# A change to a kernel

A Trainium2 kernel in raw Bass. Each change is traced through the code before it is run; then its result is given, and at the end why.

## The inputs

From the reference program:

~~~python
D_MODEL = 1024
BATCH = 1
SEQ = 128
DEPTH = 1
DEC_BATCH = 1
DEC_SEQ = 256
PAST_LEN = 128
GRID_W = 64
D_S5 = 3 * D_MODEL // 4
S5_GROUP = 16
S5_GROUPS = D_S5 // S5_GROUP
S5_STATE = 64
N_DIR = 2
DT_MIN = 1e-3
DT_MAX = 1e-1
D_FNET = D_MODEL - D_S5
FNET_GROUPS = 4
FNET_GROUP = D_FNET // FNET_GROUPS
N_BRANCH = 2
D_IN = D_S5 + D_FNET + N_BRANCH * D_MODEL
N_EXPERTS = 64
TOP_K = 6
N_EXPERT_GROUPS = 8
TOPK_GROUPS = 4
D_EXPERT = D_MODEL // 4
D_SHARED = D_MODEL // 4
ROUTED_SCALE = 2.5
N_MOD = 6
EPS = 1e-6
kernel_name = "s5_fnet_moe_prefix_diffusion_step"
~~~

The reference program's inputs, by name, type and shape:

~~~text
x_prompt: float32 [1, 128, 1024]
x_sample: float32 [1, 256, 1024]
state_s5_re: float32 [1, 1, 2, 48, 64]
state_s5_im: float32 [1, 1, 2, 48, 64]
c: float32 [1, 1024]
c_ctx: float32 [1024]
w_ada: float32 [1, 1024, 6144]
b_ada: float32 [1, 6144]
norm1_g: float32 [1, 1024]
norm2_g: float32 [1, 1024]
w_in: float32 [1, 1024, 3072]
lam_re: float32 [1, 2, 48, 64]
lam_im: float32 [1, 2, 48, 64]
log_dt: float32 [1, 2, 48]
b_re: float32 [1, 2, 48, 64, 16]
b_im: float32 [1, 2, 48, 64, 16]
c_re: float32 [1, 2, 48, 16, 64]
c_im: float32 [1, 2, 48, 16, 64]
d_skip: float32 [1, 768]
w_glu: float32 [1, 768, 768]
w_proj_s5: float32 [1, 768, 1024]
w_proj_f: float32 [1, 256, 1024]
w_out: float32 [1, 1024, 1024]
w_router: float32 [1, 1024, 64]
router_bias: float32 [1, 64]
w1: float32 [1, 64, 1024, 256]
w3: float32 [1, 64, 1024, 256]
w2: float32 [1, 64, 256, 1024]
ws1: float32 [1, 1024, 256]
ws3: float32 [1, 1024, 256]
ws2: float32 [1, 256, 1024]
final_norm_g: float32 [1024]
~~~

## The kernel

This version passes the check below. Parts that the changes do not touch are left out, as marked.

~~~python
from contextlib import ExitStack
import numpy as np
import concourse.bass as bass
from concourse import mybir
F32 = mybir.dt.float32
F32R = mybir.dt.float32r
I32 = mybir.dt.int32
ALU = mybir.AluOpType
ACT = mybir.ActivationFunctionType
AX_X = mybir.AxisListType.X
P = 128
D = 1024
CTX, LAT = 128, 256
TOK = CTX + LAT
NT = TOK // P
GRID_W = 64
KC = D // P
DS = 768
FT = DS // P
DF = 256
G, GH, NS = 48, 16, 64
Q = G // 2
DQ = 2 * Q
LC = 8
NC = TOK // LC
# ... lines 26 to 31 left out
N_UNITS, UNITS_SB = 15, 12
# ... lines 33 to 73 left out
def placed():
    flat = [r for batch in ROUNDS for r in batch]
    user, count, table = [None] * N_UNITS, [0] * N_UNITS, {}
# ... lines 77 to 101 left out
def shape_constants():
    p = np.arange(P)
    k = np.zeros((P, N_CONST), np.float32)
    k[:, C_ID:C_ID + P] = np.eye(P)
    k[:, C_TRI:C_TRI + P] = p[:, None] < p[None, :]
    k[:, C_ONE:C_ONE + P] = 1.0
    k[:, C_IOTA:C_IOTA + 64] = np.arange(64)
    k[:, C_M16:C_M16 + GH] = (p[:, None] % GH) == np.arange(GH)
    k[:, C_PAR:C_PAR + 32] = (p[:, None] // NS) == (np.arange(32) // GH)
    k[:, C_LOW:C_LOW + 64] = (np.arange(8)[:, None] > np.arange(8)[None, :]).reshape(-1)
    f = np.zeros((P, N_DFT))
    def dft(n):
        a = 2 * np.pi * (np.outer(np.arange(n), np.arange(n)) % n) / n
        return np.cos(a) / np.sqrt(n), np.sin(a) / np.sqrt(n)
    c, s = dft(CTX)
    f[:, F_CTX:F_CTX + 256] = np.concatenate([c, s], 1)
    c, s = dft(LAT)
    f[:, F_LAT:F_LAT + 1024] = np.concatenate([c, s], 1).reshape(2, P, 512).transpose(1, 0, 2).reshape(P, 1024)
    c, s = dft(64)
    f[:, F_BC:F_BC + P] = np.kron(np.eye(2), c)
    f[:, F_BS:F_BS + P] = -np.kron(np.eye(2), s)
    quarter = D // 4
    omega = (1.0 / (10000.0 ** (np.arange(quarter, dtype=np.float32) / quarter))).astype(np.float32)
    def emb(pos):
        a = pos.astype(np.float32)[:, None] * omega
        return np.concatenate([np.sin(a), np.cos(a)], -1)
    t = np.arange(LAT)
    pos = np.concatenate([emb(t // GRID_W), emb(t % GRID_W)], -1).astype(np.float32)
    o = np.zeros((P, N_ORDER), np.float32)
    o[:, O_POS:O_POS + E] = RANK
    blocks = [(place, b) for batch in ROUNDS for r in batch for _, w, place in r for b in range(w // SB)]
    o[:, O_BLK:O_BLK + NBK] = [RANK[place] for place, _ in blocks]
    o[:, O_OFF:O_OFF + NBK] = [SB * b for _, b in blocks]
# ... lines 135 to 141 stand in the diff
    states = lambda a: a.reshape(2, Q, 2, NS).transpose(2, 3, 0, 1).reshape(P, DQ)
    steps = np.repeat(v("log_dt")[0].reshape(2, Q, 2).transpose(2, 0, 1).reshape(2, 1, DQ), NS, axis=1).reshape(P, DQ)
    inner = lambda a: a.reshape(P, KC)
    par = [states(v("lam_re")[0]), states(v("lam_im")[0]), steps, inner(v("c_ctx")), inner(v("c")), inner(v("norm1_g")),
           inner(v("norm2_g")), v("d_skip").reshape(FT, P).T, states(v("state_s5_re")[0, 0]), states(v("state_s5_im")[0, 0])]
# ... lines 147 to 152 stand in the diff
            return ctx.enter_context(nc.semaphore(name))
        bank = [ctx.enter_context(nc.psum_tensor(f"bank{n}", [P, 512], F32)) for n in range(8)]
# ... lines 155 to 160 left out
        o_V, o_K, o_S, o_Z, o_ch = region(6144), region(1440), region(768), region(768), region(576)
        o_W, o_H, o_U, o_T, o_X, o_Y = region(10240), region(3072), region(2304), region(2048), region(3072), region(768)
# ... lines 163 to 165 left out
        def at(base, n, rows=slice(0, P)):
            return sb[rows, base:base + n] if base < o_W else early[rows, base - o_W:base - o_W + n]
        const = at(o_const, N_CONST)
        ident = const[:, C_ID:C_ID + P]
# ... lines 170 to 175 stand in the diff
        A1, A2, A4, A8 = powers
        UQ = Q // 2
        BP = at(o_A, 6144).rearrange("p (u r n s h) -> p u r n s h", u=2, r=2, n=UQ, h=GH)
# ... lines 179 to 187 stand in the diff
        Srev = at(o_S, 768).rearrange("p (b r n k) -> p b r n k", b=2, r=2, n=4)
        BT_first = at(o_B + 6144, 6144).rearrange("p (s q r n) -> p s q r n", s=12, q=2, r=2)
        BT_later = at(o_T, 2048).rearrange("p (s q r n) -> p s q r n", s=4, q=2, r=2)
# ... lines 191 to 193 left out
        dve_step, n_step = sem("dve_step"), [0]
# ... lines 195 to 198 left out
        items = ada_items[0:KC + 1] + [("in", 0, c) for c in range(4)] + ada_items[KC + 1:] + [("gate", 0, n) for n in range(8)]
        slot_of = [n % 8 for n in range(KC + 1)] + [1, 2, 3, 4] + [(5, 6, 7, 0)[n % 4] for n in range(2 * (KC + 1))] + [
            n % 5 for n in range(8)]
        where = {it: n for n, it in enumerate(items)}
        ring_in = [sem(f"ring_in{n}") for n in range(8)]
# ... lines 204 to 220 stand in the diff
        cond = misc[:, 0:16].rearrange("p (r c) -> p r c", r=2)
        g1n, g2n, dsk = misc[:, 16:24], misc[:, 24:32], misc[:, 32:38]
        gs1 = misc[:, 38:54].rearrange("p (r c) -> p r c", r=2)
# ... lines 224 to 230 stand in the diff
        CT = at(o_S, 1536).rearrange("p (r n h) -> p r n h", r=2, h=GH)
# ... lines 232 to 238 stand in the diff
        ada_sb = [at(o_K + 720, 512), at(o_K + 720, 512), at(o_X, 512)]
        fin = misc[:, 128:224].rearrange("p (r n) -> p r n", r=2)
        fin_rows = [at(o_ch + P * r, P, slice(0, DQ)) for r in range(2)]
        t1, t2 = [misc[:, 224 + 96 * k:320 + 96 * k].rearrange("p (r n) -> p r n", r=2) for k in range(2)]
        h0 = misc[:, 416:512].rearrange("p (r n) -> p r n", r=2)
        w_glu = at(o_W, FT * DS).rearrange("p (k n) -> p k n", k=FT)
        w_p5 = at(o_W + FT * DS, 5 * D).rearrange("p (k n) -> p k n", k=5)
# ... lines 246 to 252 stand in the diff
        Y_BANKS = ((6, 1), (3, 2))
        def y_place(f, q4, a):
            b = (q4 + a) % 2
# ... lines 256 to 264 stand in the diff
            def load(n):
                kind, b, c = items[n]
                before = [items[m] for m in range(n) if slot_of[m] == slot_of[n]]
                if before and before[-1][0] == "ada":
                    sp.wait_ge(ring_used, ada_items.index(before[-1]) + 1)
                elif before and before[-1][0] == "in":
                    sp.wait_ge(z_mm, NT)
                elif before:
                    sp.wait_ge(gl_mm, 2 * before[-1][2] + 2)
                dst = ring[slot_of[n]]
                if kind == "ada" and c < KC:
                    src = i["w_ada"][0].rearrange("(p c) n -> p c n", c=KC)[:, c, 2048 * b:2048 * (b + 1)]
                elif kind == "ada":
# ... lines 278 to 284 stand in the diff
                sp.dma_start(dst, src).then_inc(ring_in[slot_of[n]], 16)
            def x_tile(j):
                src = i["x_prompt"][0] if j == 0 else i["x_sample"][0, (j - 1) * P:j * P, :]
                sp.dma_start(xbuf[j], src).then_inc(s_x[j], 16)
            sp.dma_start(at(o_K, 3 * DQ), i["p_states"][:, PAR_S5:PAR_S5 + 3 * DQ]).then_inc(s_rows, 16)
            sp.dma_start(misc[:, 0:38], i["p_states"][:, PAR_MISC:PAR_MISC + 38]).then_inc(s_cond, 16)
# ... lines 291 to 305 stand in the diff
            sp.wait_ge(gl_mm, 16)
            sp.dma_start(w_glu, i["w_glu"][0].rearrange("(k p) n -> p k n", p=P)).then_inc(glu_in, 16)
            sp.dma_start(w_p5, i["w_proj_s5"][0, 0:5 * P, :].rearrange("(k p) n -> p k n", p=P)).then_inc(p5_in, 16)
            sp.wait_ge(fin_row, 2)
            sp.dma_start(o["st_re"][0, 0].rearrange("d (q a) n -> (d q) (a n)", a=2), fin_rows[0]
                         ).then_inc(dram_out, 16)
            sp.dma_start(o["st_im"][0, 0].rearrange("d (q a) n -> (d q) (a n)", a=2), fin_rows[1]
# ... lines 313 to 318 stand in the diff
            act.wait_ge(s_rows, 16)
            nc.scalar.activation(DT, LD, ACT.Exp).then_inc(prm_act, 1)
            act.wait_ge(prm_dve, 1)
            nc.scalar.activation(MG, XRE, ACT.Exp).then_inc(prm_act, 1)
            act.wait_ge(prm_dve, 2)
            nc.scalar.activation(SN, RR, ACT.Sin).then_inc(prm_act, 1)
            nc.scalar.activation(SH, RH, ACT.Sin).then_inc(prm_act, 1)
# ... lines 326 to 338 stand in the diff
                    nc.scalar.activation(hT[:, 4 * h:4 * h + 4, j * P:(j + 1) * P],
                                         bank[1 + 2 * j + h][:, :].rearrange("p (c t) -> p c t", c=4), ACT.Copy).then_inc(xT_ok, 1)
            def ada_rows(b):
                act.wait_ge(ring_used, (KC + 1) * (b + 1))
                nc.scalar.activation(ada_sb[b], bank[ada_bank[b]][:, :], ACT.Copy).then_inc(ada_row, 1)
                act.wait_ge(ada_row, b + 1)
                for j in range(4):
                    n = 2048 * b + 512 * j
# ... lines 347 to 363 stand in the diff
                                     ).then_inc(bt_ok, 1)
            def sum_cols(n):
                _, d, q = GROUPS[n]
                act.wait_ge(v_mm, n + 1)
# ... lines 368 to 370 left out
                ins.then_inc(v_ok, 1)
            def kernel_cols(f):
                act.wait_ge(kk_mm, f + 1)
# ... lines 374 to 393 stand in the diff
            for r in range(2):
                for a in range(2):
# ... lines 396 to 427 stand in the diff
                    table_rows(n + 1)
                sum_cols(n)
# ... lines 430 to 432 left out
            act.wait_ge(cp_first, 4)
            for j in range(NT):
                act.wait_ge(z_mm, j + 1)
                nc.scalar.activation(Z[:, j, :], mid_bank("z", j)[:, 0:DF], ACT.Copy).then_inc(z_ok, 1)
            ada_rows(2)
            act.wait_ge(ada_out, 192)
            def stored_kernels(f):
                for half in range(2):
                    act.wait_ge(t_T, 2 * f + half + 1)
                    nc.scalar.activation(Tt[:, f % 2, :, 4 * half:4 * half + 4, :].rearrange("p g t h -> p t g h"),
                                         bank[4 + half][:, :].rearrange("p (t g h) -> p t g h", t=4, h=GH), ACT.Copy).then_inc(t_ok, 1)
# ... lines 444 to 453 left out
            act.wait_ge(cp_ok, 1)
            act.wait_ge(fin_T, 1)
            for r in range(2):
                nc.scalar.activation(fin_rows[r], bank[2][0:DQ, r * P:(r + 1) * P],
                                     ACT.Copy).then_inc(fin_row, 1)
            act.wait_ge(scan_ok, 2)
            for f in range(FT):
                if f >= 2:
                    act.wait_ge(y_mm, f - 1)
                nc.scalar.activation(Srev[:, f % 2], Sin[:, :, Q + 4 * f:Q + 4 * f + 4, ::-1], ACT.Copy).then_inc(srev_ok, 1)
# ... lines 464 to 467 left out
            gelu(FT - 2)
            gelu(FT - 1)
# ... lines 470 to 480 stand in the diff
                pe.wait_ge(ring_in[slot_of[n]], 16 * (slot_of[:n].count(slot_of[n]) + 1))
                return ring[slot_of[n]]
            def ada(n0, n1):
                for _, b, c in ada_items[n0:n1]:
                    w = arrived(("ada", b, c))
                    for j in range(4):
                        lhs = csil[:, c, :] if c < KC else const[0:1, C_ONE:C_ONE + 32]
                        rhs = w[:, 512 * j:512 * j + 512] if c < KC else w[0:1, 512 * j:512 * j + 512]
                        ins = nc.tensor.matmul(bank[ada_bank[b]][32 * j:32 * j + 32, :], lhs, rhs, start=c == KC, stop=c == KC - 1)
                    ins.then_inc(ring_used, 1)
            def mid_free(kind, n):
                at_ = MID.index((kind, n))
                if at_ >= 2:
                    before, m = MID[at_ - 2]
                    pe.wait_ge(dict(u=u_ok, kk=kk_ok, z=z_ok)[before], m + 1)
            def u_chunk(f):
                mid_free("u", f)
                for c in range(KC):
                    if f == 0:
                        if c < H_DVE:
                            pe.wait_ge(hT_dve, c + 1)
                        else:
                            pe.wait_ge(hT_act, c - H_DVE + 1)
                    ins = nc.tensor.matmul(mid_bank("u", f)[:, 0:TOK], w_in(c)[:, f * P:(f + 1) * P], hT[:, c, :],
                                           start=c == 0, stop=c == KC - 1)
                ins.then_inc(u_mm, 1)
            def w_in(c):
                return arrived(("in", 0, c // 2)).rearrange("p (c n) -> p c n", c=2)[:, c % 2]
            def z_rows(j):
                mid_free("z", j)
                for c in range(KC):
# ... lines 512 to 548 stand in the diff
                    ins = nc.tensor.transpose(bank[1 + n % 2][:, x * P:(x + 1) * P],
                                              BP[:, u % 2, x % 2, q % UQ + x // 2].rearrange("p s h -> p (s h)"), ident)
                ins.then_inc(bt_T, 1)
            def sums(n):
# ... lines 553 to 559 stand in the diff
                    for a in range(2):
                        ins = nc.tensor.matmul(bank[5 + n % 2][64 * a:64 * a + 64, x * NC:(x + 1) * NC],
                                               table_of(n)[:, x // 2, x % 2, 64 * a:64 * a + 64], U[:, 2 * (q + x // 2) + a, :],
                                               start=True, stop=True)
                ins.then_inc(v_mm, 1)
# ... lines 565 to 569 left out
                        ins = nc.tensor.matmul(mid_bank("kk", f)[32 * q:32 * q + 32, c0:c0 + P], Cpad[:, r, d * Q + 4 * f + q, :],
                                               BP[:, d, r, (4 * f + q) % UQ].rearrange("p s h -> p (s h)"),
                                               start=n == 0, stop=n == 3, skip_group_check=True)
                ins.then_inc(kk_mm, 1)
            def gates(m):
# ... lines 575 to 585 left out
                    ins = nc.tensor.matmul(bank[gate_bank[m % 2]][:, 0:TOK], w[:, c, P * (m % 2):P * (m % 2) + P], hT[:, c, :],
                                           start=c == 0, stop=c == KC - 1)
# ... lines 588 to 597 stand in the diff
                for a in range(2):
# ... lines 599 to 650 stand in the diff
                    ada(25 + j, 26 + j)
            def kernels(f):
                for half in range(2):
                    if f >= 1:
                        pe.wait_ge(t_ok, 2 * (f - 1) + half + 1)
# ... lines 656 to 660 left out
            def outputs(f):
                pe.wait_ge(t_ok, 2 * f + 2)
                pe.wait_ge(srev_ok, f + 1)
                if f == 0:
                    pe.wait_ge(scan_ok, 2)
                    pe.wait_ge(cp_ok, 1)
                if f >= 2:
                    pe.wait_ge(y_ok, f - 1)
                if f == 1:
                    pe.wait_ge(fin_row, 2)
# ... lines 671 to 695 left out
            pe.wait_ge(kk_ok, FT)
            pe.wait_ge(z_ok, NT)
            pe.wait_ge(v_ok, NG)
# ... lines 699 to 701 left out
            pe.wait_ge(fin_ok, 1)
            for r in range(2):
                ins = nc.tensor.transpose(bank[2][0:DQ, r * P:(r + 1) * P], fin[:, r], ident)
            ins.then_inc(fin_T, 1)
# ... lines 706 to 716 left out
        def first_vector(dve):
            def step(ins):
                n_step[0] += 1
                ins.then_inc(dve_step, 1)
                dve.wait_ge(dve_step, n_step[0])
            tt = nc.vector.tensor_tensor
            ts = nc.vector.tensor_scalar
            stt = nc.vector.scalar_tensor_tensor
            nc.vector.memset(csil[:, :, :], 0.0).then_inc(zero_ok, 1)
            dve.wait_ge(s_rows, 16)
            step(ts(LR, LR, -1e-4, None, ALU.min))
            dve.wait_ge(prm_act, 1)
            tt(TH, LI, DT, ALU.mult)
            tt(XRE, LR, DT, ALU.mult).then_inc(prm_dve, 1)
            dve.wait_ge(prm_dve, 1)
# ... lines 732 to 737 left out
            ts(RH, RR, 0.5, None, ALU.mult).then_inc(prm_dve, 1)
# ... lines 739 to 742 left out
            dve.wait_ge(prm_act, 4)
            (n1, i1), r1 = (A1[0][:, 0], A1[0][:, 1]), A1[1]
            step(tt(CS, SH, SH, ALU.mult))
# ... lines 746 to 752 stand in the diff
            step(tt(T1, T1, T2, ALU.add))
            step(tt(q_ch[1], T1, DEN, ALU.mult))
            tt(T1, i1, LR, ALU.mult)
            step(tt(T2, NRr, LI, ALU.mult))
# ... lines 757 to 769 stand in the diff
                imag = imag[:, ::-1, cols] if conj else imag[:, :, cols]
                t = pw_tmp[:, 0:2 * n * k].rearrange("p (r n k) -> p r n k", r=2, n=n)
                tt(t, src[:, ::-1], imag.unsqueeze(3).to_broadcast([P, 2, n, k]), ALU.mult)
# ... lines 773 to 775 left out
            def bp_level(u, m, n0=0, n1=UQ):
                d, half = UNITS[u]
                w = max(m, 1)
                cols = slice(d * Q + half * UQ + n0, d * Q + half * UQ + n1)
                unit = BP[:, u % 2, :, n0:n1]
                if m == 0:
                    return turn(flat(unit[:, :, :, 7:8] if d == 0 else unit[:, :, :, 0:1]), BL[:, :, cols, :], q_ch, cols, False)
                src = unit[:, :, :, 8 - w:8] if d == 0 else unit[:, :, :, 0:w]
                dst = unit[:, :, :, 8 - 2 * w:8 - w] if d == 0 else unit[:, :, :, w:2 * w]
                return turn(flat(dst), flat(src), {1: A1, 2: A2, 4: A4}[m], cols, False)
            def bp_last(u):
                bp_level(u, 4, UQ // 2, UQ).then_inc(bp_ok, 1)
                dve.wait_ge(bp_ok, u + 1)
            def cp_level(u, m, n0=0, n1=UQ):
                d, half = UNITS[u]
# ... lines 791 to 795 left out
                src = unit[:, :, :, 0:w] if d == 0 else unit[:, :, :, 8 - w:8]
                dst = unit[:, :, :, w:2 * w] if d == 0 else unit[:, :, :, 8 - 2 * w:8 - w]
                return turn(flat(dst), flat(src), {1: A1, 2: A2, 4: A4}[m], cols, True)
            def lag_zero(f):
                dve.wait_ge(kk_act, f + 1)
                w = (LC - 1) * GH
                stt(out=KK[:, f, w:w + GH], in0=const[:, C_M16:C_M16 + GH], scalar=dsk[:, f:f + 1],
# ... lines 803 to 826 stand in the diff
            step(bp_level(1, 4, 0, UQ // 2))
# ... lines 828 to 838 left out
            dve.wait_ge(xT_ok, 2 * NT)
            for c in range(H_DVE):
                for r, cols in enumerate((slice(0, CTX), slice(CTX, TOK))):
                    ins = ts(hT[:, c, cols], hT[:, c, cols], gs1[:, r, c:c + 1], mod[:, r, 0, c:c + 1], ALU.mult, ALU.add)
                ins.then_inc(hT_dve, 1)
# ... lines 844 to 846 left out
            dve.wait_ge(bt_T, NG // 2)
# ... lines 848 to 852 left out
            dve.wait_ge(v_mm, NG // 2)
            dve.wait_ge(cneg_ok, 1)
            for u in range(4):
                step(cp_level(u, 0))
                nc.vector.tensor_copy(misc[:, 97:98], misc[:, 16:17]).then_inc(cp_first, 1)
# ... lines 858 to 864 left out
            nc.vector.tensor_copy(misc[:, 97:98], misc[:, 16:17]).then_inc(cp_ok, 1)
            dve.wait_ge(v_ok, NG)
            dve.wait_ge(ring_used, len(ada_items))
            scan_c, scan_l = sem("scan_c"), sem("scan_l")
            S4 = Sin.rearrange("p r (d q) k -> p r d q k", d=2)
            Aii, Arr = A8[0], A8[1].unsqueeze(1).to_broadcast([P, 2, DQ])
            def cols(v, ctx_seq, j):
                f, b = (j, CC * 2 + j) if ctx_seq else (CC + j, j)
                return v[:, :, 0, :, f], v[:, :, 1, :, b]
            dve.wait_ge(s_c, 32)
            h04 = h0.rearrange("p r (d q) -> p r d q", d=2)
            for d, (c, l) in enumerate(zip(cols(S4, True, 0), cols(S4, False, 0))):
                nc.vector.memset(c, 0.0)
                nc.vector.tensor_copy(l, h04[:, :, d]).then_inc(scan_l, 1)
# ... lines 879 to 881 left out
            for j in range(32):
                for ctx_seq in (True, False):
# ... lines 884 to 897 left out
                    tt(s, s, x, ALU.add).then_inc(fin_ok if last else sm, 1)
                    if not last:
# ... lines 900 to 904 left out
                        if not ctx_seq and j == 30:
                            ins.then_inc(scan_ok, 2)
# ... lines 907 to 956 left out
        (w3_in, dft_in, x2_in, pos2_in, bc_in, wr_in, ws_in, ws2_in) = [sem(n) for n in (
# ... lines 958 to 1100 left out
        with nc.Block() as block:
            @block.sync
            def _(sp):
# ... lines 1104 to 1169 left out
                def half(pairs, expert):
# ... lines 1171 to 1199 left out
            def _(pe):
# ... lines 1201 to 1342 left out
                def body(B):
# ... lines 1344 to 1362 left out
                    def turned(p):
                        pe.wait_ge(hid_ok, rd(1, p + 1))
                        for f in range(2):
                            ins = nc.tensor.transpose(bank[4][:, f * P:(f + 1) * P], hid[:, p % 2, f:FE:2], ident)
                        ins.then_inc(hidT_mm, 1)
# ... lines 1368 to 1427 left out
            def _(act):
# ... lines 1429 to 1434 left out
                def squares2(j):
# ... lines 1436 to 1441 left out
                    nc.scalar.activation(nst[:, 8 + j:9 + j], nst[:, 4 + j:5 + j], ACT.Sqrt).then_inc(n2_rt, 1)
# ... lines 1443 to 1460 left out
                for f in range(2):
                    act.wait_ge(sh_mm, 2 * f + 1)
                    nc.scalar.activation(hs[:, f], bank[2 + 2 * f][:, 0:TOK], ACT.Silu).then_inc(sh_si, 1)
                    if f == 0:
                        act.wait_ge(H_ok, 3)
                        for j in range(NT):
                            nc.scalar.activation(Hh[:, j], H[:, j], ACT.Copy).then_inc(h_high_ok, 1)
                for j in range(NT):
                    for n in range(2):
                        act.wait_ge(sy_mm, 2 * j + n + 1)
                        nc.scalar.activation(ACC[:, j, 512 * n:512 * n + 512], bank[6 + n][:, :], ACT.Copy).then_inc(sy_ok, 1)
                    if j == 0:
                        act.wait_ge(pos_mm, PG_TURNED)
                        for x in range(2):
                            nc.scalar.activation(pgT[:, x], bank[2 + x][0:E, 0:TOK], ACT.Copy).then_inc(sy_ok, 1)
                def body(B):
# ... lines 1477 to 1485 left out
                    def turned(p):
                        act.wait_ge(hidT_mm, rd(1, p + 1))
                        nc.scalar.activation(hidT.rearrange("p f s -> p (f s)"), bank[4][:, 0:2 * P], ACT.Copy).then_inc(hidT_ok, 1)
                    def down(p):
                        for h in range(2):
                            act.wait_ge((y0_mm, y1_mm)[h], rd(1, p + 1))
                            nc.scalar.activation(YR[:, 0, p % 2, 512 * h:512 * h + 512], bank[y_bank[p][h]][:, :], ACT.Copy).then_inc(y_high, 1)
                    for c in range(0, KC, 2):
                        act.wait_ge(gather_mm, bt(8, c + 1))
                        nc.scalar.activation(XT[:, c, 0:B.slots], bank[0][:, 0:B.slots], ACT.Copy).then_inc(xt_act, 1)
# ... lines 1496 to 1516 left out
                for j in range(NT):
                    act.wait_ge(x3_ok, j + 1)
                    nc.scalar.activation(at(o_A + 6 * 2048 + j * D, D), X[:, j], ACT.Square,
                                         accum_out=nst[:, j:j + 1]).then_inc(n2_sq, 1)
                    act.wait_ge(n2_ms, NT + j + 1)
# ... lines 1522 to 1527 stand in the diff
                    pool.tensor_tensor(X[:, j], X[:, j], ACC[:, j], ALU.add).then_inc(xg_ok, 1)
            @block.vector
            def _(dve):
                first_vector(dve)
                def step(ins):
                    n_step[0] += 1
                    ins.then_inc(dve_step, 1)
                    dve.wait_ge(dve_step, n_step[0])
                tt, ts, stt = nc.vector.tensor_tensor, nc.vector.tensor_scalar, nc.vector.scalar_tensor_tensor
                v8 = lambda v: v.rearrange("p (k s) -> p k s", k=BATCH)
                iota8 = iota.unsqueeze(1).to_broadcast([P, BATCH, SL])
                def block_slots(b):
# ... lines 1540 to 1547 left out
                    tt(gates_id[:, :, 1, 0:nk], g, gates_id[:, :, 0, 0:nk].bitcast(F32), ALU.subtract).then_inc(gates_ok, 1)
# ... lines 1549 to 1580 left out
                def norm(j):
                    dve.wait_ge(n2_sq, j + 1)
                    ts(nst[:, 4 + j:5 + j], nst[:, j:j + 1], 1.0 / D, EPS, ALU.mult, ALU.add).then_inc(n2_ms, 1)
# ... lines 1584 to 1586 left out
                    ts(xn[:, j], XR[:, j], nst[:, 12 + j:13 + j], None, ALU.mult).then_inc(n2_xn, 1)
# ... lines 1588 to 1691 left out
                tt, ts, stt = nc.vector.tensor_tensor, nc.vector.tensor_scalar, nc.vector.scalar_tensor_tensor
# ... lines 1693 to 1708 left out
                def step(ins):
                    n_step[0] += 1
                    ins.then_inc(dve_step, 1)
                    dve.wait_ge(dve_step, n_step[0])
# ... lines 1713 to 1822 left out
                class Tail:
# ... lines 1824 to 1826 left out
                    def step(self, ins):
                        self.count += 1
                        ins.then_inc(tail_step, 1)
                        dve.wait_ge(tail_step, self.n(TS, FIRST + self.count))
                    def row(self, v):
                        return v.unsqueeze(1).to_broadcast([P, BATCH, E])
                    def items(self):
# ... lines 1834 to 1861 left out
                def output(j):
                    dve.wait_ge(x3_ok, j + 1)
                    dve.wait_ge(n2_sq, NT + j + 1)
                    ts(nst[:, 4 + j:5 + j], nst[:, j:j + 1], 1.0 / D, EPS, ALU.mult, ALU.add).then_inc(n2_ms, 1)
# ... lines 1866 to 1876 left out
def kernel(**inputs):
    import concourse.bacc as bacc
# ... lines 1879 to 1886 stand in the diff
    r = run_bass_kernel_spmd(nc, [arrays], core_ids=[0])
    return tuple(r.results[0][name] for name in OUTS)
~~~

## The check

Each version is built for the chip and then run in the instruction-level simulator with its race detector on. The run must end, and the outputs must be finite and agree with the reference within bounds. A version can fail by a data race, a semaphore race, a deadlock, NaN or inf, wrong values, a read of memory that it has not written, or a refusal by the build. The simulator fills memory that was never written with NaN and refuses most reads of bytes that still belong to an earlier tile. The race detector takes semaphore waits and drains, with what follows from them, as order. Queue order serves between TensorE's matmuls and transposes, except in the row-tile case below; on another engine it does not order a compute instruction's write after an earlier compute instruction's read, whatever the distance. It also counts as data races, when nothing orders them, two engines on one PSUM bank and 32-partition quadrant, reads included; two matmuls from different row tiles of one tiling mode into one bank and quadrant; and two Pool instructions in which different Q7 cores both read or both write the same 16 partitions, the cores being counted from each operand's start partition. A wait on an engine's compute instruction covers its earlier compute instructions. Most reads of SBUF or PSUM bytes last written under another tensor's name are refused, padding included.

## Change 1, to the kernel above

~~~diff
--- before.py
+++ after.py
@@ -135,7 +135,8 @@
     o[:, O_REV:O_REV + E] = E - 1 - np.arange(E)
     o[:, O_REVC] = E - 1 - p
     o[:, O_IOTAC] = p
-    return k, f.astype(np.float32), pos, o
+    halves = [pos[0:P, 512:], pos[0:P, 0:512], pos[P:2 * P, 0:512]]
+    return k, f.astype(np.float32), pos, o, np.ascontiguousarray(np.concatenate(halves, 1))
 PAR_S5, PAR_MISC, PAR_H0, N_PAR = 0, 3 * DQ, 3 * DQ + 38, 5 * DQ + 38
 def laid_by_state(inputs):
     v = lambda name: np.asarray(inputs[name], np.float32)
@@ -147,6 +148,10 @@
     b = [v(n)[0].reshape(2, Q, 2, NS, GH).transpose(2, 3, 0, 1, 4).reshape(P, DQ * GH) for n in ("b_re", "b_im")]
     c = [v(n)[0].reshape(2, Q, 2, GH, NS).transpose(2, 4, 0, 1, 3).reshape(P, DQ * GH) for n in ("c_re", "c_im")]
     return [np.ascontiguousarray(np.concatenate(a, 1)) for a in (par, b, c)]
+def with_channels_first(w_in):
+    w = np.asarray(w_in, np.float32)[0]
+    u = w[:, 0:DS].reshape(D, FT, LC, GH).transpose(0, 1, 3, 2).reshape(D, DS)
+    return np.ascontiguousarray(np.concatenate([u, w[:, DS:DS + DF]], 1))
 def build(nc, i, o):
     with ExitStack() as ctx:
         def sem(name):
@@ -170,6 +175,7 @@
         mod = at(o_mod, 96).rearrange("p (r m c) -> p r m c", r=2, m=6)
         misc = at(o_misc, 528)
         ada_dram = nc.dram_tensor("ada_dram", [2, 6 * D], F32).ap()
+        u_dram = nc.dram_tensor("u_dram", [FT, LC, P, NC], F32).ap()
         x2_dram = nc.dram_tensor("x2_dram", [P, NT, D], F32).ap()
         chan = at(o_ch, 576).rearrange("p (k a n) -> p k a n", k=4, n=DQ)
         powers = [(chan[:, k, 0:2], chan[:, k, 2]) for k in range(4)]
@@ -179,9 +185,8 @@
         CP = at(o_B, 12288).rearrange("p (r n s h) -> p r n s h", r=2, n=DQ, h=GH)
         KK = at(o_K, FT * KW).rearrange("p (f k) -> p f k", f=FT)
         hT = at(o_H, KC * TOK).rearrange("p (c t) -> p c t", c=KC)
-        uT = at(o_U, FT * TOK).rearrange("p (f t) -> p f t", f=FT)
+        uT = at(o_T, 5 * TOK).rearrange("p (b s k) -> p b s k", b=5, s=LC)
         U = at(o_U, G * NC).rearrange("p (g k) -> p g k", g=G)
-        Uc = at(o_T, 2048, slice(0, NC)).rearrange("p (b n) -> p b n", b=2)
         V = at(o_V, 2 * DQ * NC).rearrange("p (d r q k) -> p r d q k", d=2, r=2, q=Q)
         GLT = at(o_A + 6144, 16 * TOK).rearrange("p (m t) -> p m t", m=16)
         Sin = at(o_A, 2 * DQ * NC).rearrange("p (r n k) -> p r n k", r=2, n=DQ)
@@ -204,17 +209,18 @@
         ring_used = sem("ring_used")
         s_const, s_cond, s_rows, s_c, s_b = [sem(n) for n in ("s_const", "s_cond", "s_rows", "s_c", "s_b")]
         s_x = [sem(f"s_x{n}") for n in range(3)]
-        s_pos = [sem(f"s_pos{n}") for n in range(2)]
+        s_pos = [sem("s_pos0")]
         s_csil, ada_row, ada_out, s_mod, s_gs1 = [sem(n) for n in (
             "s_csil", "ada_row", "ada_out", "s_mod", "s_gs1")]
-        prm_act, prm_dve, cneg_ok, cpad_ok, bp_ok, cp_first, cp_ok = [sem(n) for n in (
-            "prm_act", "prm_dve", "cneg_ok", "cpad_ok", "bp_ok", "cp_first", "cp_ok")]
-        nrm_xt, nrm_sq, nrm_ms, nrm_rt, diag_ok, xT_mm, xT_ok, hT_dve, hT_act = [sem(n) for n in (
-            "nrm_xt", "nrm_sq", "nrm_ms", "nrm_rt", "diag_ok", "xT_mm", "xT_ok", "hT_dve", "hT_act")]
+        prm_act, prm_dve, first_power, power_step, cneg_ok, cpad_ok, bp_ok, cp_first, cp_ok = [sem(n) for n in (
+            "prm_act", "prm_dve", "first_power", "power_step", "cneg_ok", "cpad_ok", "bp_ok", "cp_first", "cp_ok")]
+        nrm_xt, nrm_sq, nrm_ms, nrm_rt, nrm_rs, nrm_xn, xT_mm, xT_ok, hT_dve, hT_act = [sem(n) for n in (
+            "nrm_xt", "nrm_sq", "nrm_ms", "nrm_rt", "nrm_rs", "nrm_xn", "xT_mm", "xT_ok", "hT_dve", "hT_act")]
         u_mm, u_ok, z_mm, z_ok, kk_mm, kk_act, kk_ok, zero_ok = [sem(n) for n in (
             "u_mm", "u_ok", "z_mm", "z_ok", "kk_mm", "kk_act", "kk_ok", "zero_ok")]
-        uc_T, uc_ok, u2_T, u2_ok, bt_T, bt_ok, v_mm, v_ok, scan_ok, fin_ok, fin_T, fin_row, dram_out = [sem(n) for n in (
-            "uc_T", "uc_ok", "u2_T", "u2_ok", "bt_T", "bt_ok", "v_mm", "v_ok", "scan_ok", "fin_ok", "fin_T", "fin_row", "dram_out")]
+        us_out, ul_in = [sem(f"us_out{n}") for n in range(2)], [sem(f"ul_in{n}") for n in range(2)]
+        bt_T, bt_ok, v_mm, v_ok, scan_ok, fin_ok, fin_T, fin_row, dram_out = [sem(n) for n in (
+            "bt_T", "bt_ok", "v_mm", "v_ok", "scan_ok", "fin_ok", "fin_T", "fin_row", "dram_out")]
         gl_mm, gl_ok, t_T, t_ok, srev_ok, y_mm, y_ok = [sem(n) for n in (
             "gl_mm", "gl_ok", "t_T", "t_ok", "srev_ok", "y_mm", "y_ok")]
         glu_in, p5_in = sem("glu_in"), sem("p5_in")
@@ -224,7 +230,7 @@
         gs2 = misc[:, 54:70].rearrange("p (r c) -> p r c", r=2)
         nst = misc[:, 72:96]
         csil = misc[:, 128:384].rearrange("p (c m) -> p c m", m=32)
-        tmpc = at(o_K + 864, 96).rearrange("p (a n) -> p a n", n=DQ)
+        tmpc = at(o_K + 864, 192).rearrange("p (a n) -> p a n", n=DQ)
         LR, LI, LD, DT, TH, XRE, KQ, RR, RH, SN, SH, CS, MG, DEN, NRr, T1, T2 = [at(o_K + DQ * k, DQ) for k in range(17)]
         q_rows = at(o_K + 1296, 144).rearrange("p (a n) -> p a n", n=DQ)
         q_ch = (q_rows[:, 0:2], q_rows[:, 2])
@@ -232,7 +238,6 @@
         BL = at(o_V + 4608, 1536).rearrange("p (r n h) -> p r n h", r=2, h=GH)
         Cpad = at(o_X, 3072).rearrange("p (r n m) -> p r n m", r=2, m=32)
         pw_tmp = at(o_Y, 768)
-        diag = at(o_V, NT * P).rearrange("p (j t) -> p j t", j=NT)
         xbuf = [at(o_T, D), at(o_T + D, D), at(o_U + D, D)]
         xsq = at(o_U, D)
         ada_bank = [0, 0, 7]
@@ -246,7 +251,7 @@
         UNITS = [(d, half) for half in range(2) for d in range(2)]
         GROUPS = [(u, d, half * UQ + 2 * k) for u, (d, half) in enumerate(UNITS) for k in range(UQ // 2)]
         NG = len(GROUPS)
-        MID = [("u", 0), ("u", 1), ("kk", 0), ("kk", 1), ("kk", 2), ("u", 2), ("u", 3), ("u", 4), ("u", 5),
+        MID = [("u", 0), ("kk", 0), ("kk", 1), ("kk", 2), ("u", 1), ("u", 2), ("u", 3), ("u", 4), ("u", 5),
                ("kk", 3), ("kk", 4), ("kk", 5), ("z", 0), ("z", 1), ("z", 2)]
         gate_bank = (0, 7)
         H_DVE = 5
@@ -256,9 +261,6 @@
             return bank[Y_BANKS[f % 2][a]][64 * b:64 * b + NC, P * (q4 // 2):P * (q4 // 2) + P]
         def mid_bank(kind, n):
             return bank[3 + MID.index((kind, n)) % 2]
-        def uc_copy(f, half):
-            dst = Uc[:, f % 2].rearrange("p (g s h) -> p s g h", g=8, h=GH)[:, 4 * half:4 * half + 4]
-            return dst, bank[1 + half][0:NC, :].rearrange("p (s g h) -> p s g h", s=4, h=GH)
         def table_of(n):
             return BT_first[:, n] if n < NG // 2 else BT_later[:, n % 4]
         def first_sync(sp):
@@ -278,7 +280,7 @@
                     dst, src = ring[slot_of[n]][0:1], i["b_ada"][:, 2048 * b:2048 * (b + 1)]
                 elif kind == "in":
                     dst = dst.rearrange("p (c n) -> p c n", c=2)
-                    src = i["w_in"][0].rearrange("(p c) n -> p c n", c=KC)[:, 2 * c:2 * c + 2, 0:1024]
+                    src = i["p_u"].rearrange("(p c) n -> p c n", c=KC)[:, 2 * c:2 * c + 2, :]
                 else:
                     dst = dst.rearrange("p (c n) -> p c n", c=KC)
                     src = i["w_in"][0].rearrange("(p c) n -> p c n", c=KC)[:, :, 1024 + 256 * c:1280 + 256 * c]
@@ -291,15 +293,32 @@
             sp.dma_start(BL.rearrange("p r n h -> p (r n h)"), i["p_b"]).then_inc(s_b, 16)
             x_tile(0)
             x_tile(1)
-            sp.dma_start(at(o_H, D), i["k_pos"][0:P, :]).then_inc(s_pos[0], 16)
+            sp.dma_start(at(o_H, 3 * 512), i["k_grid"]).then_inc(s_pos[0], 16)
             x_tile(2)
-            sp.dma_start(at(o_H + D, D), i["k_pos"][P:2 * P, :]).then_inc(s_pos[1], 16)
             sp.dma_start(const, i["k_const"]).then_inc(s_const, 16)
-            for n in range(KC + 5):
+            for n in range(KC + 1):
                 load(n)
             sp.dma_start(CT.rearrange("p r n h -> p (r n h)"), i["p_c"]).then_inc(s_c, 16)
+            for n in range(KC + 1, KC + 5):
+                load(n)
             sp.dma_start(h0.rearrange("p r n -> p (r n)"), i["p_states"][:, PAR_H0:PAR_H0 + 2 * DQ]).then_inc(s_c, 16)
-            for n in range(KC + 5, len(items)):
+            for n in range(KC + 5, KC + 9):
+                load(n)
+            def u_out(f):
+                sp.wait_ge(u_ok, f + 1)
+                sp.dma_start(u_dram[f].rearrange("s p k -> p s k"), uT[:, f % 5]).then_inc(us_out[f % 2], 16)
+            def u_back(f):
+                sp.wait_ge(us_out[f % 2], 16 * (f // 2 + 1))
+                sp.dma_start(U[:, 8 * f:8 * f + 8, :].rearrange("p g k -> p (g k)"), u_dram[f].rearrange("s (h g) k -> (s h) (g k)", h=GH)
+                             ).then_inc(ul_in[f // 3], 16)
+            u_out(0)
+            for f in range(1, FT):
+                u_out(f)
+                u_back(f - 1)
+                load(KC + 7 + 2 * f)
+                load(KC + 8 + 2 * f)
+            u_back(FT - 1)
+            for n in range(KC + 9 + 2 * (FT - 1), len(items)):
                 load(n)
             sp.wait_ge(ada_out, 192)
             sp.dma_start(dft, i["k_dft"]).then_inc(dft_in, 16)
@@ -313,6 +332,19 @@
                          ).then_inc(dram_out, 16)
             sp.wait_ge(dram_out, 32)
             sp.wait_ge(y_mm, FT)
+        def first_gpsimd(pool):
+            pool.wait_ge(first_power, 1)
+            for k in range(3):
+                (xi, xr), (yi, yr) = powers[k], powers[k + 1]
+                if k:
+                    pool.wait_ge(power_step, 2 * k)
+                pool.tensor_tensor(tmpc[:, 0], xr, xr, ALU.mult)
+                pool.tensor_tensor(tmpc[:, 1], xi[:, 1], xi[:, 1], ALU.mult)
+                pool.tensor_tensor(tmpc[:, 2], xr, xi[:, 0], ALU.mult)
+                pool.tensor_tensor(tmpc[:, 3], xr, xi[:, 1], ALU.mult).then_inc(power_step, 1)
+                pool.wait_ge(power_step, 2 * k + 1)
+                pool.tensor_tensor(yr, tmpc[:, 0], tmpc[:, 1], ALU.subtract)
+                pool.tensor_tensor(yi, tmpc[:, 2:4], tmpc[:, 2:4], ALU.add).then_inc(power_step, 1)
         def first_scalar(act):
             act.wait_ge(zero_ok, 1)
             nc.scalar.activation(misc[:, 96:97], csil[:, 0, 0:1], ACT.Exp)
@@ -326,13 +358,19 @@
             act.wait_ge(s_cond, 16)
             for r in range(2):
                 nc.scalar.activation(csil[:, :, r], cond[:, r], ACT.Silu).then_inc(s_csil, 1)
+            nc.scalar.activation(misc[:, 98:99], csil[:, 0, 2:3], ACT.Sqrt)
             for j in range(NT):
-                act.wait_ge(nrm_xt, j + 1)
                 if j:
+                    act.wait_ge(nrm_xt, j)
                     act.wait_ge(nrm_sq, j)
+                else:
+                    act.wait_ge(s_x[0], 16)
                 nc.scalar.activation(xsq, xbuf[j], ACT.Square, accum_out=nst[:, j:j + 1]).then_inc(nrm_sq, 1)
             act.wait_ge(nrm_ms, 1)
             nc.scalar.activation(nst[:, 8:8 + NT], nst[:, 4:4 + NT], ACT.Sqrt).then_inc(nrm_rt, 1)
+            act.wait_ge(nrm_rs, 1)
+            for j in range(NT):
+                nc.scalar.activation(xbuf[j], xbuf[j], ACT.Copy, scale=nst[:, 12 + j:13 + j]).then_inc(nrm_xn, 1)
             for j in range(NT):
                 for h in range(2):
                     act.wait_ge(xT_mm, 2 * j + h + 1)
@@ -347,17 +385,15 @@
                     act.dma_start(ada_dram[:, n:n + 512], ada_sb[b][32 * j:32 * j + 2, :]).then_inc(ada_out, 16)
             def u_rows(f):
                 act.wait_ge(u_mm, f + 1)
-                nc.scalar.activation(uT[:, f, :], mid_bank("u", f)[:, 0:TOK], ACT.Copy).then_inc(u_ok, 1)
-            def chunk_rows(f):
-                for half in range(2):
-                    act.wait_ge(uc_T, 2 * f + half + 1)
-                    nc.scalar.activation(*uc_copy(f, half), ACT.Copy).then_inc(uc_ok, 1)
-            def chunk_cols(f):
-                act.wait_ge(u2_T, f + 1)
-                nc.scalar.activation(U[:, 8 * f:8 * f + 8, :].rearrange("p g k -> p (g k)"), bank[5 + f % 2][:, 0:8 * NC],
-                                     ACT.Copy).then_inc(u2_ok, 1)
+                if f == 5:
+                    act.wait_ge(us_out[0], 16)
+                nc.scalar.activation(uT[:, f % 5], mid_bank("u", f)[:, 0:TOK].rearrange("p (k s) -> p s k", s=LC), ACT.Copy
+                                     ).then_inc(u_ok, 1)
             def table_rows(n):
                 act.wait_ge(bt_T, n + 1)
+                if n == NG // 2:
+                    act.wait_ge(us_out[0], 48)
+                    act.wait_ge(us_out[1], 48)
                 if n >= NG // 2 + 4:
                     act.wait_ge(v_mm, n - 3)
                 nc.scalar.activation(table_of(n).rearrange("p q r n -> p (q r n)"), bank[1 + n % 2][:, :], ACT.Copy
@@ -374,20 +410,16 @@
                 w, b = (LC - 1) * GH, mid_bank("kk", f)
                 nc.scalar.activation(KK[:, f, 0:w], b[:, 0:w], ACT.Copy)
                 nc.scalar.activation(KK[:, f, w + GH:KW], b[:, w + GH:KW], ACT.Copy).then_inc(kk_act, 1)
+            for n in range(6):
+                table_rows(n)
             ada_rows(0)
-            table_rows(0)
             act.wait_ge(s_gs1, 1)
             for c in range(H_DVE, KC):
                 for r, cols in enumerate((slice(0, CTX), slice(CTX, TOK))):
                     ins = nc.scalar.activation(hT[:, c, cols], hT[:, c, cols], ACT.Identity, scale=gs1[:, r, c:c + 1],
                                                bias=mod[:, r, 0, c:c + 1])
                 ins.then_inc(hT_act, 1)
-            table_rows(1)
-            table_rows(2)
-            u_rows(0)
-            for n in range(3, 9):
-                table_rows(n)
-            act.wait_ge(s_c, 32)
+            act.wait_ge(s_c, 16)
             act.wait_ge(s_const, 16)
             nc.scalar.activation(CT[:, 1], CT[:, 1], ACT.Copy, scale=-1.0).then_inc(cneg_ok, 1)
             act.wait_ge(cneg_ok, 1)
@@ -396,32 +428,23 @@
                     ins = nc.scalar.activation(Cpad[:, r, :, GH * a:GH * a + GH], CT[:, r], ACT.Copy,
                                                scale=const[:, C_PAR + GH * a:C_PAR + GH * a + 1])
             ins.then_inc(cpad_ok, 1)
+            u_rows(0)
+            kernel_cols(0)
+            for n in range(6, 9):
+                table_rows(n)
+            kernel_cols(1)
+            kernel_cols(2)
             u_rows(1)
-            kernel_cols(0)
-            kernel_cols(1)
-            chunk_rows(0)
-            kernel_cols(2)
             for n in range(9, NG // 2):
                 table_rows(n)
             u_rows(2)
-            chunk_cols(0)
-            chunk_rows(1)
-            chunk_cols(1)
-            chunk_rows(2)
-            chunk_cols(2)
+            u_rows(3)
+            u_rows(4)
+            u_rows(5)
             for n in range(NG // 2):
                 sum_cols(n)
-            u_rows(3)
-            u_rows(4)
-            chunk_rows(3)
-            u_rows(5)
-            chunk_cols(3)
-            chunk_rows(4)
-            chunk_cols(4)
             act.wait_ge(ada_out, 64)
             ada_rows(1)
-            chunk_rows(5)
-            chunk_cols(5)
             table_rows(NG // 2)
             for n in range(NG // 2, NG):
                 if n + 1 < NG:
@@ -470,11 +493,10 @@
         def first_tensor(pe):
             pe.wait_ge(s_const, 16)
             def transposed(j):
-                pe.wait_ge(diag_ok, j + 1)
+                pe.wait_ge(nrm_xn, j + 1)
                 for h in range(2):
                     for c in range(4):
-                        ins = nc.tensor.matmul(bank[1 + 2 * j + h][:, c * P:(c + 1) * P], xbuf[j][:, 4 * h + c:D:KC], diag[:, j],
-                                               start=True, stop=True)
+                        ins = nc.tensor.transpose(bank[1 + 2 * j + h][:, c * P:(c + 1) * P], xbuf[j][:, 4 * h + c:D:KC], ident)
                     ins.then_inc(xT_mm, 1)
             def arrived(it):
                 n = where[it]
@@ -512,37 +534,12 @@
                     ins = nc.tensor.matmul(mid_bank("z", j)[:, 0:DF], hT[:, c, j * P:(j + 1) * P], w_in(c)[:, DS:DS + DF],
                                            start=c == 0, stop=c == KC - 1)
                 ins.then_inc(z_mm, 1)
-            def by_chunk(f):
-                pe.wait_ge(u_ok, f + 1)
-                if f == 0:
-                    pe.wait_ge(bt_ok, 9)
-                elif f == 1:
-                    pe.wait_ge(bt_ok, NG // 2)
-                else:
-                    pe.wait_ge(uc_ok, 2 * f)
-                for half in range(2):
-                    for k in range(4):
-                        ins = nc.tensor.transpose(bank[1 + half][0:NC, k * P:(k + 1) * P], uT[:, f, 4 * half + k:TOK:LC], ident)
-                    ins.then_inc(uc_T, 1)
-            def turned(f):
-                pe.wait_ge(uc_ok, 2 * f + 2)
-                if f == 3:
-                    pe.wait_ge(v_ok, NG // 2)
-                elif f >= 2:
-                    pe.wait_ge(u2_ok, f - 1)
-                for k in range(8):
-                    ins = nc.tensor.transpose(bank[5 + f % 2][:, k * NC:(k + 1) * NC], Uc[:, f % 2, P * k:P * k + P], ident[0:NC, 0:NC])
-                ins.then_inc(u2_T, 1)
             def table(n):
                 u, d, q = GROUPS[n]
                 if n % (NG // 4) == 0:
                     pe.wait_ge(bp_ok, u + 1)
                 if n == 0:
                     pe.wait_ge(xT_ok, 2)
-                if n == 9:
-                    pe.wait_ge(uc_ok, 2)
-                if n == NG // 2:
-                    pe.wait_ge(uc_ok, 2 * FT)
                 if n >= 2:
                     pe.wait_ge(bt_ok, n - 1)
                 for x in range(4):
@@ -553,7 +550,7 @@
                 u, d, q = GROUPS[n]
                 pe.wait_ge(bt_ok, n + 1)
                 if n % (NG // 2) == 0:
-                    pe.wait_ge(u2_ok, 3 if n == 0 else FT)
+                    pe.wait_ge(ul_in[n // (NG // 2)], 48)
                 if n >= 2:
                     pe.wait_ge(v_ok, n - 1)
                 for x in range(4):
@@ -588,10 +585,15 @@
                 ins.then_inc(gl_mm, 1)
             pe.wait_ge(s_csil, 2)
             ada(0, 3)
-            for j in range(NT):
-                transposed(j)
-            ada(3, KC + 1)
-            table(0)
+            transposed(0)
+            transposed(1)
+            ada(3, 4)
+            transposed(2)
+            ada(4, 6)
+            for n in range(6):
+                table(n)
+                if n % 2:
+                    ada(6 + n // 2, 7 + n // 2)
             pe.wait_ge(ada_row, 1)
             pick_rows = ident.rearrange("p (j x) -> p j x", x=32)[:, :, 0:2]
             for c in range(KC):
@@ -599,52 +601,37 @@
                     ins = nc.tensor.matmul(bank[7][64 * a:64 * a + 64, 8 * c:8 * c + 8], ada_sb[0][:, c:512:KC], pick_rows,
                                            start=True, stop=True)
             ins.then_inc(s_mod, 1)
-            table(1)
-            table(2)
             u_chunk(0)
-            for n in range(3, 9):
-                table(n)
-            u_chunk(1)
             pe.wait_ge(cpad_ok, 1)
             lag_kernels(0)
+            for n in range(6, 9):
+                table(n)
             lag_kernels(1)
-            by_chunk(0)
             lag_kernels(2)
+            u_chunk(1)
             for n in range(9, NG // 2):
                 table(n)
+            ada(9, 11)
             u_chunk(2)
-            turned(0)
-            by_chunk(1)
-            ada(9, 11)
-            turned(1)
-            by_chunk(2)
             ada(11, 13)
-            turned(2)
-            for n in range(NG // 2):
-                sums(n)
             u_chunk(3)
             ada(13, 15)
             u_chunk(4)
-            by_chunk(3)
-            ada(15, 16)
+            ada(15, 17)
             u_chunk(5)
-            turned(3)
-            by_chunk(4)
-            ada(16, 18)
-            turned(4)
-            by_chunk(5)
-            ada(18, 20)
-            turned(5)
+            ada(17, 18)
+            for n in range(NG // 2):
+                sums(n)
             table(NG // 2)
             for n in range(NG // 2, NG):
                 if n + 1 < NG:
                     table(n + 1)
                 sums(n)
                 if n % 3 == 2:
-                    ada(20 + (n - NG // 2) // 3, 21 + (n - NG // 2) // 3)
+                    ada(18 + (n - NG // 2) // 3, 19 + (n - NG // 2) // 3)
             for f in range(3, FT):
                 lag_kernels(f)
-            ada(24, 25)
+                ada(19 + f, 20 + f)
             for j in range(NT):
                 z_rows(j)
                 if j < 2:
@@ -746,7 +733,7 @@
             step(ts(CS, CS, -2.0, 1.0, ALU.mult, ALU.add))
             tt(i1, MG, SN, ALU.mult)
             step(tt(r1, MG, CS, ALU.mult))
-            ts(n1, i1, -1.0, None, ALU.mult)
+            ts(n1, i1, -1.0, None, ALU.mult).then_inc(first_power, 1)
             step(ts(NRr, r1, 1.0, None, ALU.subtract))
             tt(T1, i1, LI, ALU.mult)
             step(tt(T2, NRr, LR, ALU.mult))
@@ -757,13 +744,6 @@
             step(tt(T1, T1, T2, ALU.subtract))
             step(tt(q_ch[0][:, 1], T1, DEN, ALU.mult))
             step(ts(q_ch[0][:, 0], q_ch[0][:, 1], -1.0, None, ALU.mult))
-            def squared(k):
-                (xi, xr), (yi, yr) = powers[k], powers[k + 1]
-                tt(tmpc[:, 0], xr, xr, ALU.mult)
-                tt(tmpc[:, 1], xi[:, 1], xi[:, 1], ALU.mult)
-                stt(out=yi[:, 0], in0=xr, scalar=-2.0, in1=xi[:, 1], op0=ALU.mult, op1=ALU.mult)
-                step(stt(out=yi[:, 1], in0=xr, scalar=2.0, in1=xi[:, 1], op0=ALU.mult, op1=ALU.mult))
-                step(tt(yr, tmpc[:, 0], tmpc[:, 1], ALU.subtract))
             def turn(dst, src, power, cols, conj):
                 n, k = dst.shape[2], dst.shape[3]
                 imag, real = power
@@ -803,24 +783,20 @@
                     in1=mid_bank("kk", f)[:, w:w + GH], op0=ALU.mult, op1=ALU.add).then_inc(kk_ok, 1)
             dve.wait_ge(s_b, 16)
             step(bp_level(0, 0))
-            step(bp_level(0, 1))
-            dve.wait_ge(s_x[0], 16)
-            ts(nst[:, 23:24], xbuf[0][:, 0:1], 1.0, None, ALU.mult).then_inc(nrm_xt, 1)
+            dve.wait_ge(s_pos[0], 16)
             for j in range(1, NT):
                 dve.wait_ge(s_x[j], 16)
-                dve.wait_ge(s_pos[j - 1], 16)
-                tt(xbuf[j], xbuf[j], at(o_H + (j - 1) * D, D), ALU.add).then_inc(nrm_xt, 1)
-            for k in range(3):
-                squared(k)
-            step(bp_level(0, 2))
+                tt(xbuf[j][:, 0:512], xbuf[j][:, 0:512], at(o_H + 512 * j, 512), ALU.add)
+                tt(xbuf[j][:, 512:D], xbuf[j][:, 512:D], at(o_H, 512), ALU.add).then_inc(nrm_xt, 1)
+            step(bp_level(0, 1))
             dve.wait_ge(nrm_sq, NT)
             ts(nst[:, 4:4 + NT], nst[:, 0:NT], 1.0 / D, EPS, ALU.mult, ALU.add).then_inc(nrm_ms, 1)
+            dve.wait_ge(nrm_rt, 1)
+            nc.vector.reciprocal(nst[:, 12:12 + NT], nst[:, 8:8 + NT]).then_inc(nrm_rs, 1)
+            dve.wait_ge(power_step, 4)
+            step(bp_level(0, 2))
+            dve.wait_ge(power_step, 6)
             step(bp_level(0, 4, 0, UQ // 2))
-            dve.wait_ge(nrm_rt, 1)
-            step(nc.vector.reciprocal(nst[:, 12:12 + NT], nst[:, 8:8 + NT]))
-            dve.wait_ge(s_const, 16)
-            for j in range(NT):
-                ts(diag[:, j], ident, nst[:, 12 + j:13 + j], None, ALU.mult).then_inc(diag_ok, 1)
             bp_last(0)
             for m in (0, 1, 2):
                 step(bp_level(1, m))
@@ -1522,6 +1498,7 @@
                     nc.scalar.activation(nst[:, 8 + j:9 + j], nst[:, 4 + j:5 + j], ACT.Sqrt).then_inc(n2_rt, 1)
             @block.gpsimd
             def _(pool):
+                first_gpsimd(pool)
                 pool.wait_ge(fin_in, 32)
                 for j in range(NT):
                     pool.wait_ge(gated_ok, j + 1)
@@ -1879,8 +1856,9 @@
     from concourse.bass_utils import run_bass_kernel_spmd
     nc = bacc.Bacc("TRN2", target_bir_lowering=False, num_devices=1, dynamic_dma_scratch_size=1024)
     arrays = {name: np.ascontiguousarray(inputs[name]) for name in _INS}
-    arrays.update(zip(("k_const", "k_dft", "k_pos", "k_order"), shape_constants()))
+    arrays.update(zip(("k_const", "k_dft", "k_pos", "k_order", "k_grid"), shape_constants()))
     arrays.update(zip(("p_states", "p_b", "p_c"), laid_by_state(inputs)))
+    arrays["p_u"] = with_channels_first(inputs["w_in"])
     i = {name: nc.dram_tensor(name, a.shape, mybir.dt.from_np(a.dtype), kind="ExternalInput").ap() for name, a in arrays.items()}
     o = {name: nc.dram_tensor(name, shape, F32, kind="ExternalOutput").ap() for name, shape in OUTS.items()}
     build(nc, i, o)
~~~

### Trace

1. The hunks in order.
- Constants: a fifth array `k_grid` [128, 1536]; `with_channels_first` permutes the u columns of `w_in`.
- Buffers: DRAM `u_dram`; `uT` moves to `o_T` as five slots of 384; `Uc` and `diag` go; `tmpc` grows to 192.
- Semaphores: `first_power`, `power_step`, `nrm_rs`, `nrm_xn`, `us_out[2]`, `ul_in[2]` are new; `uc_*`, `u2_*`, `diag_ok` go.
- `MID` is reordered; banks 3 and 4 still alternate.
- Sync: one grid DMA, CT's DMA moved forward, `u_out`/`u_back` interleaved with ring loads.
- Pool: powers squared there.
- Scalar: in-place scaling of `xbuf`, new order, `s_c` wait lowered from 32 to 16.
- Tensor: transposes of `xbuf` with `ident`, chunk transposes removed, `ada` calls respaced, `sums` waits on `ul_in`.
- Vector: half-width position adds, `squared` removed, new `power_step` waits.
- Host: arrays for `k_grid` and `p_u`.

2. Position grid. `halves` is second-half columns, then first-half columns of tile 1, then of tile 2. For j=1 the adds read 512..1023 and 0..511; for j=2, 1024..1535 and 0..511. The right half depends on `t % 64`, so both tiles share it. `s_pos[0]` and `s_x[j]` are waited for. Scalar overwrites `o_H` as hT only after `xT_mm`, which follows `nrm_xn`, `nrm_rs` and hence the adds. Closed.

3. Does the in-place scale race with the earlier squares? Vector waits `nrm_sq` 3 before `nrm_ms`, and Scalar waits `nrm_ms` 1 and `nrm_rs` 1 before writing `xbuf`. That chain orders the write after the reads. The TensorE transposes wait `nrm_xn` j+1.

4. Pool powers. k=0: four products, the last brings `power_step` to 1, a wait for 1, then yr and yi bring it to 2. k=1 waits 2, reaches 3, then 4; k=2 waits 4, reaches 5, then 6. Doubling xr·xi[:,0] and xr·xi[:,1] gives both signs. All operands are SBUF, so the Trainium skill's ban on GpSimd touching PSUM does not bite. `first_power` rides on n1, after r1's step. Vector's waits for 4 and 6 precede its later use.

5. Does `tmpc`, `o_K`+864..1055, collide with `ada_sb[0]`, `o_K`+720..1231? Scalar's `ada_rows(0)` now follows `table_rows(0)`, which needs `bt_T`, hence `bp_ok` 1, hence Vector past `power_step` 6. Pool has finished by then.

6. Banks 3 and 4. The TensorE order u0, kk0, kk1, kk2, u1..u5, kk3.. equals `MID`. kk1 waits `u_ok` 1, kk2 waits `kk_ok` 1, u1 waits `kk_ok` 2. Scalar serves u0, kk0, tables 6–8, kk1, kk2, u1 in a matching order. Vector's `lag_zero` calls are in lines left out, so nothing is built on them.

7. `uT` slots. `u_rows(5)` reuses slot 0 after `us_out[0]` reaches 16. `u_out(2)` is issued only after `u_back(0)` has waited for that 16, so no other DMA can fill the count. `BT_later`, over the same bytes, waits 48 on both, which are the totals of three DMAs each. Closed.

8. `act.wait_ge(s_c, 16)`: CT and h0 both increment `s_c` by 16. h0 is issued after `load(9)`..`load(12)`, whose waits are on `ring_used` 2..5; none waits for CT. The Trainium skill says two DMAs in flight on one semaphore can together fill a count before the first has landed. So 16 can be met by mixed increments. This is a possible semaphore race.

9. Ring loads against `u_back`. UQ=12, so NG = 4·6 = 24 and NG//2 = 12. Items 0–8 are ada 0–8, items 9–12 the "in" weights, item 13 is ada 9, item 26 is ada 22.
Slots from item 13 follow `(5, 6, 7, 0)[n % 4]`: ada 18 has n=9, slot 6; ada 22 has n=13, slot 6.
SP loop: f=1 loads 17 and 18, needing `ring_used` 10 and 11; f=2 loads 19 and 20, needing 12 and 13; f=3 loads 21 and 22, needing 14 and 15; f=4 loads 23 and 24, needing 16 and 17; f=5 loads 25 and 26, needing 18 and 19.

10. When does TensorE bring `ring_used` to each? Ada 0–8 end with table 5. Then `ada(9, 11)`, `ada(11, 13)` after u2, `ada(13, 15)` after u3, `ada(15, 17)` after u4 and `ada(17, 18)` after u5 give 18. Trips f=1..4 are therefore met, and `load(25)`, needing 18, passes.

11. Can `load(26)` pass? It waits `ring_used` >= 19, the use of ada 18. The only call covering ada 18 is `ada(18 + (n - NG // 2) // 3, ...)`, first taken where n % 3 == 2, so n=14, after `sums(12)`, `sums(13)` and `sums(14)`.
Before its matmuls `sums(12)` has `pe.wait_ge(ul_in[n // (NG // 2)], 48)`, that is `ul_in[1]` >= 48.
`ul_in[1]` receives 16 from each of `u_back(3)`, `u_back(4)` and `u_back(5)`. Trips f=4 and f=5 issue the first two; `u_back(FT - 1)` stands after the loop, behind `load(26)`.
SP thus waits for `ring_used` 19, TensorE waits for `ul_in[1]` 48, which stays at 32, and the missing 16 lies behind SP's wait. It is a closed cycle.

12. Could another increment break it? No other printed line increments `ul_in`, and all `ring_used` increments are in `ada`. `ul_in[0]` for `sums(0)` is met by `u_back(0..2)`, issued in trips 1–3, so the run does get as far as `sums(12)`.

13. Ada totals otherwise agree: 18–21 in the loop, 22–24 beside the lag kernels, 25–26 with z, 27 in all.

14. Weighing. The cycle between `load(26)` and `sums(12)` holds on every schedule, since it depends on no timing. The `s_c` 16 wait is the rival: earlier in the program, but dependent on how its DMA increments are judged. The forecast is a hang, with the semaphore race as second candidate.

Verdict before the run: it deadlocks (chance of passing: 3 in 100).

### Result

The version failed with a semaphore race.

~~~text
SemaphoreRace: Activation (I-6997) waits for semaphore $113 s_c >= 16, which can be met by SP (I-70) (incremented it to 16) and also by SP (I-79) (incremented it to 32): on hardware the wait may pass after either.
~~~

## Trying a fix

Step 8 found it: I-70 is CT's DMA, I-79 h0's, and Activation's wait is the lowered `s_c` 16. SP must see CT's 16 before issuing h0. Steps 9 to 11 also hold: `u_back(FT - 1)` must precede `load(26)`, so both are mended.

~~~diff
--- before.py
+++ after.py
@@ -302,4 +302,5 @@
             for n in range(KC + 1, KC + 5):
                 load(n)
+            sp.wait_ge(s_c, 16)
             sp.dma_start(h0.rearrange("p r n -> p (r n)"), i["p_states"][:, PAR_H0:PAR_H0 + 2 * DQ]).then_inc(s_c, 16)
             for n in range(KC + 5, KC + 9):
@@ -316,7 +317,8 @@
                 u_out(f)
                 u_back(f - 1)
+                if f == FT - 1:
+                    u_back(f)
                 load(KC + 7 + 2 * f)
                 load(KC + 8 + 2 * f)
-            u_back(FT - 1)
             for n in range(KC + 9 + 2 * (FT - 1), len(items)):
                 load(n)
~~~

h0's increment now follows the increments that Activation's wait counts, so that race closes, and Vector still reaches 32. CT's DMA waits on nothing later. `u_back(5)` needs only `us_out[1]` 48, so `ul_in[1]` reaches 48 before `load(26)` and `sums(12)` can run. No semaphore or space is added. The remaining risk is a fault in Vector's left-out lines, such as the order of its `lag_zero` calls. A pass is more likely than not. Chance of passing: 77 in 100.

The patched version passed the check.

The run confirms that both hunks together pass, not on a chip. The new `sp.wait_ge(s_c, 16)` cures the race but adds more order than needed: every DMA behind h0's on the sync queue also waits for CT to land. A semaphore of h0's own, which Vector would wait for as well as for CT's, would need no such wait, so "SP must see CT's 16 before issuing h0" is too strong. The moved `u_back(5)` was not tested alone, and "must precede" is too strong: using ada 18 before `sums(12)` would also let `load(26)` pass.

## Why change 1 failed

For a wait for at least a count, an increment that the wait did not count is safe when it is ordered after the wait, or after the increments that the wait counted. In the failing version h0's increment was ordered after neither. The Trainium skill's DMA page backs the rule: completion is not FIFO per issuing engine, and two DMAs in flight on one semaphore can together fill a count early.

Before the change both printed waits asked for 32, the total of both DMAs, so neither could pass early.

By that page a chip could be harmed: Scalar may scale `CT[:, 1]` and build `Cpad` before CT has landed. How often is not run.

The trace in hindsight. Step 8 found the real fault but called it only "a possible semaphore race". Step 14 repeated this with "dependent on how its DMA increments are judged" and put the hang first. The check lists a semaphore race among the failures, and no printed line orders h0's increment after Scalar's wait or after CT's increment, so the fault does not depend on timing. Step 14 rightly placed the wait earlier in the program, but did not use this: Scalar reaches the `s_c` wait before `u_rows(0)`, while the cycle needs `sums(12)`, after all six u chunks.

The cycle of steps 9 to 12 recounts correctly, but no run showed it: the race was reported first, and the patched version mends both at once.

To carry over. When a change lowers a wait below the total of a semaphore that two DMAs raise, check whether the later DMA is held back until that wait has passed or until the earlier DMA has landed. If it is held back by neither, the waiting engine has not already waited for that count, and the run gets as far as the wait and both DMAs, expect the semaphore race, whatever hang lies further down the program.
